# A change to a kernel

A Trainium2 kernel in Tile. Each change is traced through the code before it is run; then its result is given, and at the end why.

## The inputs

From the reference program:

~~~python
D_MODEL = 2048
BATCH = 1
SEQ = 256
DEPTH = 1
GRID_W = 64
MIX_W = D_MODEL
RWKV_W = MIX_W // 2
ATTN_W = MIX_W - RWKV_W
HEAD_DIM = 64
RWKV_HEADS = RWKV_W // HEAD_DIM
ATTN_Q_HEADS = ATTN_W // HEAD_DIM
ATTN_KV_HEADS = 4
KV_GROUPS = ATTN_Q_HEADS // ATTN_KV_HEADS
KV_W = ATTN_KV_HEADS * HEAD_DIM
DECAY_LORA = 96
AAA_LORA = 96
GATE_LORA = 256
GN_EPS = 64e-5
ROPE_THETA = 10000.0
ROPE_AXIS_DIM = HEAD_DIM // 2
Q_BLOCK = 128
NORM_EPS = 1e-6
PEER_HEADS = 8
PEER_KEY_DIM = 256
PEER_HALF = PEER_KEY_DIM // 2
N_KEYS = 128
N_EXPERTS = N_KEYS * N_KEYS
PEER_TOPK = 16
PEER_CHUNK = 128
RWKV_SPLITS = (RWKV_W, 2 * RWKV_W, 3 * RWKV_W,
               3 * RWKV_W + DECAY_LORA, 3 * RWKV_W + 2 * DECAY_LORA,
               3 * RWKV_W + 2 * DECAY_LORA + AAA_LORA, 3 * RWKV_W + 2 * DECAY_LORA + 2 * AAA_LORA)
RWKV_COLS = 3 * RWKV_W + 2 * DECAY_LORA + 2 * AAA_LORA + GATE_LORA
IN_SPLITS = (RWKV_COLS, RWKV_COLS + ATTN_W, RWKV_COLS + ATTN_W + KV_W)
def setup_inputs(seed: int = 0) -> dict:
    key = jax.random.key(seed)
    ks = jax.random.split(key, 32)
    L, D, C = DEPTH, D_MODEL, RWKV_W
    nrm = lambda k, shape, scale: jax.random.normal(k, shape, jnp.float32) * scale
    return {
        "x": nrm(ks[0], (BATCH, SEQ, D), 1.0),
        "w_in": nrm(ks[1], (L, D, IN_COLS), D ** -0.5),
        "mu_prev": jax.random.uniform(ks[2], (L, RWKV_COLS), jnp.float32, 0.0, 0.5),
        "mu_next": jax.random.uniform(ks[3], (L, RWKV_COLS), jnp.float32, 0.0, 0.5),
        "w0": jax.random.uniform(ks[4], (L, 2, C), jnp.float32, -6.0, -1.0),
        "w2": nrm(ks[5], (L, 2, DECAY_LORA, C), 0.5 * DECAY_LORA ** -0.5),
        "a0": nrm(ks[6], (L, 2, C), 0.1),
        "a2": nrm(ks[7], (L, 2, AAA_LORA, C), AAA_LORA ** -0.5),
        "g2": nrm(ks[8], (L, GATE_LORA, C), GATE_LORA ** -0.5),
        "k_k": 0.85 + nrm(ks[9], (L, C), 0.05),
        "k_a": 1.0 + nrm(ks[10], (L, C), 0.05),
        "r_k": nrm(ks[11], (L, RWKV_HEADS, HEAD_DIM), 0.1),
        "lnx_w": 1.0 + nrm(ks[12], (L, C), 0.02),
        "lnx_b": nrm(ks[13], (L, C), 0.01),
        "q_norm_w": 1.0 + nrm(ks[14], (L, HEAD_DIM), 0.02),
        "k_norm_w": 1.0 + nrm(ks[15], (L, HEAD_DIM), 0.02),
        "w_out": nrm(ks[16], (L, MIX_W, D), MIX_W ** -0.5),
        "norm1_w": 1.0 + nrm(ks[17], (L, D), 0.02),
        "norm2_w": 1.0 + nrm(ks[18], (L, D), 0.02),
        "w_pq": nrm(ks[19], (L, D, PEER_HEADS * PEER_KEY_DIM), D ** -0.5),
        "sub_keys": nrm(ks[20], (L, PEER_HEADS, 2, N_KEYS, PEER_HALF), PEER_HALF ** -0.5),
        "u_tab": nrm(ks[21], (L, N_EXPERTS, D), D ** -0.5),
        "v_tab": nrm(ks[22], (L, N_EXPERTS, D), 0.1),
        "normf_w": 1.0 + nrm(ks[23], (D,), 0.02),
    }
def setup_inputs(seed=0):
    import zlib
    import numpy as np
    out = dict(_drawn_inputs(seed))
    spreads = {}
    factors = {'w2': 5.91,
     'a0': 3.881,
     'k_k': 13.094,
     'k_a': 2.672,
     'lnx_w': 32.976,
     'lnx_b': 59.427,
     'q_norm_w': 8.0,
     'k_norm_w': 8.0,
     'norm1_w': 3.825,
     'norm2_w': 34.085,
     'normf_w': 8.29}
    for name, (base, spread) in spreads.items():
        noise = np.random.default_rng([zlib.crc32(name.encode()), seed]).standard_normal(out[name].shape)
        drawn = base * np.exp(spread * noise) if base else spread * noise
        out[name] = __import__('jax').numpy.asarray(drawn.astype(out[name].dtype))
    for name, factor in factors.items():
        out[name] = (out[name] * factor).astype(out[name].dtype)
    return out
~~~

## The kernel

This version passes the check below. Parts that the changes do not touch are left out, as marked.

~~~python
import math
import numpy as np
import concourse.bass as bass
import concourse.tile as tile
from concourse import mybir
F = mybir.dt.float32
R = mybir.dt.float32r
BF = mybir.dt.bfloat16
U32 = mybir.dt.uint32
I32 = mybir.dt.int32
AF = mybir.ActivationFunctionType
OP = mybir.AluOpType
AX = mybir.AxisListType
PSUM = bass.MemoryType.PSUM
DRAM = bass.MemoryType.DRAM
PRM = {}
_o = 0
for _n, _w in (("mp", 30), ("mn", 30), ("w0", 16), ("a0", 16), ("kk", 8), ("ka", 8), ("rk", 8),
               ("lw", 8), ("lb", 8), ("qn", 1), ("kn", 1), ("n1", 16), ("n2", 16)):
    PRM[_n] = (_o, _w)
    _o += _w
NPRM = _o
CST = {}
_o = 0
for _n, _w in (("ident", 128), ("ones", 128), ("bones", 128), ("ml", 64), ("mr", 64),
               ("md", 32), ("h01", 2), ("carry", 256), ("iota", 128)):
    CST[_n] = (_o, _w)
    _o += _w
NCST = _o
RAWB = 4
NSB = 26
AHEAD = 3
ROUTE = 21
IRATE = (3, 4)
STEP = 2000
EXPC = float(np.exp(-0.5))
def constants():
    c = np.zeros((128, NCST), np.float32)
    def put(n, v):
        o, w = CST[n]
        c[:, o:o + w] = v.reshape(128, w)
    p = np.arange(128)
    h, l = p // 64, p % 64
    j = np.arange(64)
    put("ident", np.eye(128))
    put("ones", np.ones((128, 128)))
    put("bones", (h[:, None] == h[None]).astype(float))
    put("ml", (l[:, None] < j[None]).astype(float))
    put("mr", (l[:, None] <= j[None]).astype(float))
    put("md", -(l[:, None] % 32 < np.arange(32)[None]).astype(float))
    put("h01", np.stack([l < 32, l >= 32], 1).astype(float))
    put("carry", np.tile((np.arange(256) % 64 != 0).astype(float), (128, 1)))
    rot = np.zeros((128, 128))
    for q in range(128):
        b = q % 32
        if b < 16:
            rot[q + 16, q] = -1.0
        else:
            rot[q - 16, q] = 1.0
    swp = np.zeros((128, 128))
    swp[p, (p + 64) % 128] = 1.0
    t = np.arange(256)
    inv = (np.float32(10000.0) ** (-np.arange(0, 32, 2, dtype=np.float32) / np.float32(32))).astype(np.float32)
    ang = np.zeros((128, 256), np.float32)
    for q in range(128):
        pos = (t // 64 if (q % 64) < 32 else t % 64).astype(np.float32)
        ang[q] = pos * inv[q % 16]
    put("iota", np.tile(np.arange(128.0), (128, 1)))
    return c, np.concatenate([rot, swp, np.cos(ang), np.sin(ang)], 1).astype(np.float32)
def layout(i):
# ... lines 71 to 84 left out
    def put(n, v):
        a, wd = PRM[n]
        prm[:v.shape[0], a:a + wd] = v
# ... lines 88 to 99 left out
    put("qn", np.tile(f("q_norm_w")[0], 2)[:, None])
    put("kn", np.tile(f("k_norm_w")[0], 2)[:, None])
# ... lines 102 to 106 left out
    o["l2"] = np.ascontiguousarray(l2.transpose(2, 1, 0, 3))
    o["g2"] = np.ascontiguousarray(f("g2")[0].reshape(2, 128, 4, 256).transpose(2, 1, 0, 3))
    o["wout"] = np.ascontiguousarray(f("w_out")[0].reshape(16, 128, 16, 128).transpose(2, 1, 0, 3))
    o["wpq"] = np.ascontiguousarray(f("w_pq")[0].reshape(16, 128, 16, 128).transpose(2, 1, 0, 3))
# ... lines 111 to 115 left out
class Counted:
    def __init__(self, engine):
        self.engine, self.n = engine, 0
    def __getattr__(self, name):
        f = getattr(self.engine, name)
        def run(*args, **kw):
            size = lambda x: math.prod(x.shape[1:]) if hasattr(x, "shape") else 0
            self.n += 60 + max(map(size, args[:2]))
            return f(*args, **kw)
        return run
def body(tc, a, out, dbg={}):
    nc = tc.nc
    V, S, G, T = Counted(nc.vector), nc.scalar, nc.gpsimd, nc.tensor
    open_pools = []
    def pool(name, bufs=1, space=None, side=None):
        kw = {k: v for k, v in (("space", space), ("side", side)) if v is not None}
        if space is None or space == PSUM:
            kw["reuse_waits"] = "tile"
        c = tc.tile_pool(name=name, bufs=bufs, **kw)
        p = c.__enter__()
        open_pools.append((p, c))
        return p
    def close(*ps_):
        for q in ps_:
            i = [x[0] for x in open_pools].index(q)
            open_pools.pop(i)[1].__exit__(None, None, None)
    def tap(name, t):
        if name in dbg:
            nc.sync.dma_start(dbg[name], t)
    def mm(o, l, r, start=True, stop=True):
        T.matmul(o, l, r, start=start, stop=stop, skip_group_check=True)
    def act(o, i, f=AF.Copy, **kw):
        S.activation(o, i, f, **kw)
    def tt(e, o, x, y, op):
        e.tensor_tensor(o, x, y, op=op)
    const = pool("const")
    cst = const.tile([128, NCST], F)
    prm = const.tile([128, NPRM], F)
    nc.sync.dma_start(prm, a["prm"])
    C = lambda n: cst[:, CST[n][0]:CST[n][0] + CST[n][1]]
    Pm = lambda n, j=0, w=1: prm[:, PRM[n][0] + j:PRM[n][0] + j + w]
    ident, ones, bones = C("ident"), C("ones"), C("bones")
    der = const.tile([128, 30 + 16 + 16 + 8 + 8], F)
# ... lines 159 to 170 left out
    rstdb = const.tile([128, 256], F)
    xtp = pool("xtp", side="right")
    def hole(k, shape, dt=F):
        return (xtp if k < 4 else ldp).tile(shape, dt, name=f"h{k}")
    yp = pool("yp", side="right")
    sgl = yp.tile([128, 2, 256], F)
    def mm3(ps, sH, sL, mH, mL, start, stop):
        mm(ps, sH, mH, start, False)
        mm(ps, sH, mL, False, False)
        mm(ps, sL, mH, False, stop)
    def rsqrt(pool_, o, x, n, scale, add, guard=None):
        w = pool_.tile([128, 4, n], F, name=f"rs{n}")
# ... lines 183 to 187 left out
        for it in range(3):
            tt(V, q, y, y, OP.mult)
            tt(V, q, q, h, OP.mult)
            V.scalar_tensor_tensor(o if it == 2 else y, q, 1.5, y, op0=OP.add, op1=OP.mult)
        if guard is not None:
            V.tensor_scalar(o, o, guard, None, op0=OP.min)
    def spread(p, s):
        for b in range(2):
            T.transpose(p[:, b * 128:(b + 1) * 128], s[:, b], ident)
    pp = pool("pp", 2, PSUM)
    ps = pool("ps", 1, PSUM)
    NB = {"pr": 2, "pt": 1, "pc": 3}
    def bank(tag="pr"):
        return ps.tile([128, 512], F, name=tag, bufs=NB[tag])
    def pj(w=256):
        return pp.tile([128, w], F, name="pj")
    two = lambda p: p.rearrange("p (a b) -> p a b", a=2)
    stp = pool("st2")
    todo, raws, hl = [], {}, {}
    at_ = {"load": 0, "split": 0, "use": 0}
    def load_piece():
        i = at_["load"]
        raws[i] = stp.tile([128, 8, 128], F, name="raw", bufs=RAWB)
        todo[i][0](raws[i])
        at_["load"] += 1
    def split_piece():
        i = at_["split"]
        raw = raws.pop(i)
        H = stp.tile([128, 8, 128], R, name="wH", bufs=AHEAD + 1)
        L = stp.tile([128, 8, 128], R, name="wL", bufs=AHEAD + 1)
        act(H, raw)
        tt(todo[i][2], L, raw, H.bitcast(F), OP.subtract)
        hl[i] = (H, L)
        at_["split"] += 1
    def go():
        i = at_["use"]
        while at_["load"] < min(len(todo), i + AHEAD + RAWB):
            if at_["load"] >= at_["split"] + RAWB:
                split_piece()
            load_piece()
        while at_["split"] < min(len(todo), i + AHEAD + 1):
            split_piece()
        todo[i][1](*hl.pop(i))
        at_["use"] += 1
    def from_rows(src):
        return lambda raw: nc.sync.dma_start(raw, src)
    tasks = []
    def step():
        V.n = 0
        for t in list(tasks):
            tasks.remove(t)
            if next(t, StopIteration) is not StopIteration:
                tasks.append(t)
            if V.n >= STEP:
                break
    xp, done, zs, sgl_, tl_ = {}, set(), {}, [], []
    def x_block(n, c, evict):
        def use(H, L):
            if c == 0:
                xp[n] = bank()[:, :256] if n == 24 else pj()
            for k in range(8):
                mm3(xp[n], H[:, k], L[:, k], xS[:, c + k, 0], xS[:, c + k, 1], c + k == 0, c + k == 15)
            if c:
                tasks.append(evict(n, xp.pop(n)))
        return from_rows(a["win"][n, :, c:c + 8, :]), use, V
    def shift(n, p, zs):
        z = pools.get("at2", wk).tile([128, 256], F, name="z", bufs=2)
        tt(V, z, p, rstdb, OP.mult)
        act(zs, z, AF.Identity, scale=c0[:, n:n + 1])
        yield
        V.scalar_tensor_tensor(zs[:, 1:], z[:, :-1], Pm("mp", n), zs[:, 1:], op0=OP.mult, op1=OP.add)
        V.scalar_tensor_tensor(zs[:, :-1], z[:, 1:], Pm("mn", n), zs[:, :-1], op0=OP.mult, op1=OP.add)
    def ev_lora(n, p):
        if n == 24:
            tl_.append(wk.tile([128, 4, 256], F, name="tl"))
        t = tl_[0][:, n - 24] if n < 28 else sgl[:, n - 28]
        yield from shift(n, p, t)
        yield
        if n < 26:
            act(t, t, AF.Tanh)
        if n == 27:
            done.add("tl")
        elif n > 27:
            act(t, t, AF.Tanh, scale=0.5)
            G.tensor_scalar(t, t, 0.5, 0.5, op0=OP.mult, op1=OP.add)
            done.add(n)
    def ev_unit(n, p):
        nm, u, i = "rkv"[n // 8], n % 8 // 2, n % 2
        if i == 0:
            zs[nm, u] = wk.tile([128, 2, 256], F, name="z" + nm, bufs=2)
        yield from shift(n, p, zs[nm, u][:, i])
        done.add((n,))
    def ev_attn(n, p):
        g = (n - 30) // 2
        if g not in zA:
            zA[g] = (at if g in (0, 4) else pools["at2"]).tile([128, 2, 256], F, name=f"zA{g}")
        tt(V, zA[g][:, n % 2], p, rstdb, OP.mult)
        done.add((n,))
        yield
    pv2, vA, zA, pools = [], [], {}, {}
    def v_piece(c):
        def use(H, L):
            if c == 0:
                pv2.extend(pj() for _ in range(2))
                vA.append(at.tile([128, 2, 256], F, name="vA"))
            H, L = (t.rearrange("p (a b) n -> p a (b n)", b=2) for t in (H, L))
            for k in range(4):
                kk_ = 4 * c + k
                for b in range(2):
                    s = slice(b * 128, (b + 1) * 128)
                    mm3(pv2[b], xS[:, kk_, 0, s], xS[:, kk_, 1, s], H[:, k], L[:, k], kk_ == 0, kk_ == 15)
            if c == 3:
                for b in range(2):
                    act(vA[0][:, b], pv2[b], AF.Identity, scale=rstd[:, b])
                done.add("V")
        return (lambda raw: nc.sync.dma_start(raw.rearrange("p (a b) n -> p a (b n)", b=2),
                                              a["wv"][:, 4 * c:4 * c + 4, :])), use, V
    def out_attn(n):
        def use(H, L):
            p = pj()
            for k in range(8):
                mm3(p, H[:, k], L[:, k], yS[0][:, 8 + k, 0], yS[0][:, 8 + k, 1], k == 0, k == 7)
            tasks.append(add_out([(n, p)]))
        return from_rows(a["wout"][n, :, 8:16, :]), use, V
    def add_out(ps_):
        for n, p in ps_:
            tt(V, x2(n), p, x2(n), OP.add)
        yield
    def two_rows(m, c):
        def load(raw):
            nc.sync.dma_start(raw.rearrange("p (n k) m -> p n k m", n=2),
                              a["wout"][2 * m:2 * m + 2, :, c:c + 4, :].rearrange("n p k m -> p n k m"))
        return load
    def out_scan(m):
        def use(H, L):
            o = []
            for i in range(2):
                p = pj()
                for k in range(4):
                    mm3(p, H[:, 4 * i + k], L[:, 4 * i + k], yS[0][:, k, 0], yS[0][:, k, 1], k == 0, k == 3)
                o.append((2 * m + i, p))
            tasks.append(add_out(o))
        return two_rows(m, 0), use, V
    sqs = {}
    def square_sum(n):
        for b in range(2):
            mm(pss[:, b:b + 1], sqs[n][:, b * 128:(b + 1) * 128], ones[:, 0:1], n + b == 3, n == 15)
    def late(m):
        def use(H, L):
            for i in range(2):
                n = 2 * m + i
                p = bank()[:, :256] if n % 2 else pj()
                for k in range(4):
                    mm3(p, H[:, 4 * i + k], L[:, 4 * i + k], yS[0][:, 4 + k, 0], yS[0][:, 4 + k, 1], k == 0, k == 3)
                if n:
                    rest(n - 1)
                tt(V, x2(n), p, x2(n), OP.add)
                act(hh[:, n, 0], x2(n), AF.Copy, scale=Pm("n2", n))
                if n % 4 == 0:
                    sq[0] = s2p.tile([128, 4, 256], F, name="sq", bufs=2)
                act(sq[0][:, n % 4], x2(n), AF.Square)
        return two_rows(m, 4), use, V
    def rest(n):
        V.scalar_tensor_tensor(hh[:, n, 1], x2(n), Pm("n2", n), hh[:, n, 0].bitcast(F), op0=OP.mult, op1=OP.subtract)
        if n % 4 == 3:
            sqs[n] = s2p.tile([128, 256], F, name="sm", bufs=2)
            V.tensor_reduce(sqs[n], sq[0].rearrange("p k t -> p t k"), axis=AX.X, op=OP.add)
    sq = [None]
    LOW = -3.4e38
    qs, qp = {}, {}
    def wide(p, H, L, c):
        for k in range(8):
            mm(p, H[:, k], hh[:, c + k].rearrange("p x t -> p (x t)"), c + k == 0, False)
            mm(p[:, 0:256], L[:, k], hh[:, c + k, 0], False, c + k == 15)
    def query(n, c):
        def use(H, L):
            if c == 0:
                qp[n] = bank() if n % 2 else pj(512)
            wide(qp[n], H, L, c)
            if c:
                p = qp.pop(n)
                qs[n] = s2p.tile([128, 256], F, name="q", bufs=3)
                act(qs[n], p[:, 256:512])
                tt(V, qs[n], p[:, 0:256], qs[n], OP.add)
        return from_rows(a["wpq"][n, :, c:c + 8, :]), use, G
    def top16(vo, io, x, w):
        V.max(vo[:, 0:8], x)
        V.max_index(io[:, 0:8], vo[:, 0:8], x)
        V.match_replace(w, vo[:, 0:8], x, LOW)
        V.max(vo[:, 8:16], w)
        V.max_index(io[:, 8:16], vo[:, 8:16], w)
    scs = {}
    def scores_of(n):
        p = bank("pc").rearrange("p (a b) -> p a b", b=128)
        for b in range(2):
            mm(p[:, b], qs[n][:, b * 128:(b + 1) * 128], skT[:, n])
        scs[n] = skp.tile([128, 2, 128], F, name="sc", bufs=2)
        for b in range(2):
            act(scs[n][:, b], p[:, b], AF.Copy, scale=rstd2[:, b])
    def search(n, b):
        w = skp.tile([128, 128], F, name="mr", bufs=2)
        top16(val[:, b, n], idx[:, b, n], scs[n][:, b], w)
    SX, sp = [], []
    Sb, upp = {}, {}
    def up(i, j, c, eng):
        def use(H, L):
            if c == 0:
                upp[i, j] = bank() if j else pj(512)
            p = upp[i, j]
            wide(p, H, L, c)
            if c:
                if not j:
                    Sb[i] = SX[0][:, i % NSB] if i % NSB < 16 else sp[0].tile([128, 2, 256], F, name="S")
                act(Sb[i][:, j], p[:, 256:512])
                tt(V, Sb[i][:, j], p[:, 0:256], Sb[i][:, j], OP.add)
        return from_rows(a["u"][2 * i + j, :, c:c + 8, :]), use, eng
    pd = {}
    def down(g, dc, e0, eng):
        last = g == 15 and dc == 3
        def part(b, e0, H, L):
            aH, aL = aHL[g]
            t = slice(b * 128, (b + 1) * 128)
            for e in range(2):
                mm3(pd[0][b], aH[:, e0 + e, t], aL[:, e0 + e, t], H[:, e], L[:, e], e0 + e == 0, e0 + e == 7)
        def use(H, L):
            H, L = (t.rearrange("p (e a) b -> p e (a b)", e=2) for t in (H, L))
            if e0 == 0:
                pd[0] = [bank("pc") for _ in range(2)]
            if last and e0 == 4:
                pd[1] = H, L
                return
            for b in range(2):
                if last and e0 == 6:
                    part(b, 4, *pd[1])
                part(b, e0, H, L)
                if e0 == 6:
                    o = acc[:, b, dc * 512:(dc + 1) * 512]
                    tt(V, o, pd[0][b], o, OP.add)
                    if g == 15:
                        finish(b, dc, o)
        return from_rows(a["v"][g, dc, :, e0:e0 + 2].rearrange("p e (a b) -> p (e a) b", a=4)), use, eng
    blocks = [(8, ev_unit), (9, ev_unit)] + [(n, ev_lora) for n in range(24, 28)]
    for u in range(4):
        blocks += [(b + 2 * u + i, ev_unit) for b in (8, 0, 16)[u == 0:] for i in range(2)]
    blocks += [(n, ev_attn) for n in (38, 39, 30, 31)]
    todo += [x_block(n, c, ev) for n, ev in blocks for c in (0, 8)]
    todo += [v_piece(c) for c in range(4)]
    NQ = len(todo)
    todo += [x_block(n, c, ev_attn) for n in range(32, 38) for c in (0, 8)]
    todo += [x_block(n, c, ev_lora) for n in (28, 29) for c in (0, 8)]
    NX = len(todo)
    todo += [out_attn(n) for n in range(16)]
    NA = len(todo)
    todo += [out_scan(m) for m in range(8)]
    NO = len(todo)
    todo += [late(m) for m in range(8)]
    todo += [query(n, c) for n in range(16) for c in (0, 8)]
    ups = [(i, j, c) for i in range(64) for j in range(2) for c in (0, 8)]
    eng_of = lambda: V if len(todo) % 3 == 0 else G
    for r, (i, j, c) in enumerate(ups[:4 * NSB]):
        todo.append(up(i, j, c, V if 9 <= r < ROUTE + 68 else G))
    for g in range(16):
        for dc in range(4):
            for e0 in range(0, 8, 2):
                todo.append(down(g, dc, e0, eng_of()))
        for x in ups[4 * NSB + 16 * g:4 * NSB + 16 * g + 16]:
            todo.append(up(*x, eng_of()))
    order = tc.manual_schedule(engines={mybir.EngineType.PE, mybir.EngineType.Activation, mybir.EngineType.DVE,
                                        mybir.EngineType.Pool, mybir.EngineType.SP})
    order.__enter__()
    xS = actp.tile([128, 16, 2, 256], R, name="xy")
    yB = pool("yB")
    yb = yB.tile([128, 8, 256], F, name="yb")
    pro = pool("pro", side="right")
    xrs = [pro.tile([128, 4, 256], F, name=f"xr{c}") for c in range(4)]
    def tokens(c):
        for k in range(4):
            n = 4 * c + k
            act(xS[:, n, 0], xrs[c][:, k], AF.Copy, scale=Pm("n1", n))
            V.scalar_tensor_tensor(xS[:, n, 1], xrs[c][:, k], Pm("n1", n), xS[:, n, 0].bitcast(F),
                                   op0=OP.mult, op1=OP.subtract)
    def squares(c):
        sq = pro.tile([128, 4, 256], F, name="xq", bufs=2)
        act(sq, xrs[c], AF.Square)
        sm = pro.tile([128, 256], F, name="xs", bufs=4)
        V.tensor_reduce(sm, sq.rearrange("p k t -> p t k"), axis=AX.X, op=OP.add)
        return sm
    nc.sync.dma_start(xrs[0], a["xT"][:, 0:4, :])
    load_piece()
    for c in range(1, 4):
# ... lines 478 to 487 left out
    rstd = const.tile([128, 2, 1], F)
    dr = pool("dr", 1, DRAM)
    wk = pool("wk", 1)
# ... lines 491 to 509 left out
    at = pool("at", side="right")
    go()
    step()
    def headsum(pl, sq, s1, scale, add, guard=None, bt="pr"):
        p = bank(bt)[:, :8].rearrange("p (b i h) -> p b i h", b=2, i=2)
        for b in range(2):
            for i in range(2):
                mm(p[:, b, i], sq[:, i, b * 128:(b + 1) * 128], bones[:, 0:128:64], b + i == 0, True)
        rsqrt(pl, s1, p.rearrange("p b i h -> p (b i h)"), 8, scale, add, guard)
    def headspread(s2, s1, bt="pr"):
        p = two(bank(bt))
        for i in range(2):
            for b in range(2):
                T.transpose(p[:, i, b * 128:(b + 1) * 128],
                            s2[:, 4 * b + 2 * i:4 * b + 2 * i + 2].rearrange("p h n -> p (h n)"), ident)
        return p
    def widen(pl, s1, name, bufs=1):
        s2 = pl.tile([128, 8, 64], F, name=name, bufs=bufs)
        act(s2, s1[:, :, None].to_broadcast([128, 8, 64]))
        return s2
    D2 = [dr.tile([4, 128, 4, 8, 64], F, name=f"D{u}") for u in range(4)]
    DV = [dr.tile([4, 128, 4, 64], F, name=f"V{u}") for u in range(4)]
    own = [slice(0, 64), slice(64, 128)]
    oth = own[::-1]
    Ptp = [wk.tile([128, 4, 65], F, name=f"Pt{i}") for i in range(2)]
    for i in range(2):
        V.memset(Ptp[i][:, :, 0:1], 1.0)
    def rev(t, d):
        return t[:, ::-1] if d else t
    c4 = lambda t: t.rearrange("p (c n) -> p c n", n=64)
    bc4 = lambda n, s: C(n)[s, None, :].to_broadcast([C(n)[s].shape[0], 4, C(n).shape[1]])
    ALL = slice(0, 128)
    tri, pcs, kks, ksums, los = {}, {}, {}, {}, {}
    def heads_of(u):
        if u % 2 == 0:
            k = u // 2
            tri[k] = (ldp.tile([128, 32, 32], F, name="L21", bufs=2), ldp.tile([128, 32, 32], F, name="Ld"))
            pcs[k] = ldp.tile([128, 2, 4, 4], F, name="Pc", bufs=2)
        zk = zs["k", u]
        kk = kks[u] = wk.tile([128, 2, 256], F, name="kk", bufs=2)
        kq = ksums[u] = wk.tile([128, 2, 256], F, name="ks", bufs=2)
# ... lines 551 to 554 left out
        s1 = wk.tile([128, 8], F, name="s1")
        headsum(wk, kq, s1, 1.0, 0.0, 1e12)
        yield
        s2 = kq.rearrange("p i t -> p (i t)").rearrange("p (g n) -> p g n", n=64)
# ... lines 559 to 562 left out
    def all_heads():
        for u in range(4):
            while not ((9 + 2 * u,) in done and (u < 2 or ("P", u - 2) in done)):
                yield
            yield from heads_of(u)
            yield
    def operands(u, i, d):
# ... lines 570 to 572 left out
        tile_ = lambda shape, n: wk.tile(shape, F, name=f"{n}{i}")
# ... lines 574 to 602 left out
        AK = tile_([128, 4, 3, 64], "AK")
# ... lines 604 to 652 left out
        D = D2[u][:, :, ch].rearrange("c p x n -> p c x n")
# ... lines 654 to 659 left out
    def operand_tasks():
        last = {}
        for u in range(4):
            while not (("head", u) in done and "tl" in done):
                yield
            for d in range(2):
                los[u, d] = wk.tile([96, 2, 256], F, name=f"lo{d}")
# ... lines 667 to 711 left out
    def merge(k):
        L21 = tri[k][0]
        T1, T2 = inv[k]
        for j, u in enumerate((2 * k, 2 * k + 1)):
            TT = hole(2, [128, 16, 64])
# ... lines 717 to 738 left out
            for ch in range(4):
                nc.sync.dma_start(D2[u][:, :, ch, 7].rearrange("c p n -> p c n"), TT[:, 4 * ch:4 * ch + 4])
            yield
        done.add(("M", k))
    def inverses():
        for k in range(2):
            while fin.get(2 * k + 1, 0) < 4:
                yield
            rate = IRATE[k]
            for n, _ in enumerate(inverse(k)):
                if n % rate == rate - 1:
                    yield
            yield
            yield from merge(k)
    rope = at.tile([128, 768], F, name="rope")
    nc.sync.dma_start(rope, a["rope"])
    RP = {"rot": rope[:, 0:128], "swp": rope[:, 128:256], "cos": rope[:, 256:512], "sin": rope[:, 512:768]}
    kW = at.tile([128, 2, 256], F, name="kW")
    c2 = lambda n: RP[n][:, None, :].to_broadcast([128, 2, 256])
    def qk_block(n, w):
        z = zA[n]
        q = at.tile([128, 2, 256], F, name="aq")
# ... lines 761 to 763 left out
        s1 = at.tile([128, 8], F, name="s1")
        headsum(at, q, s1, 1.0 / 64, 1e-6)
        yield
        s2 = widen(at, s1, "aq")
        yield
        tt(V, z, z, headspread(s2, s1), OP.mult)
        yield
        p = bank()
        mm(p, RP["rot"], z)
        q = at.tile([128, 2, 256], F, name="aq")
# ... lines 774 to 778 left out
    def all_qk():
        while not {(38,), (39,)} <= done:
            yield
        yield from qk_block(4, Pm("kn"))
        p = bank()
        mm(p, RP["swp"], zA[4])
        act(kW, two(p))
        yield
        for g in range(4):
            while not {(30 + 2 * g,), (31 + 2 * g,)} <= done:
                yield
            yield from qk_block(g, Pm("qn"))
            done.add(("qk", g))
    pes, pts, sms_, pys = {}, {}, {}, {}
    def scores(e):
        at2 = pools["at2"]
        g, hq = divmod(e, 4)
        i, h = divmod(hq, 2)
        s = slice(64 * h, 64 * h + 64)
        kt = (zA[4] if g % 2 == h else kW)[s, g // 2]
        if hq == 0:
            sms_[g] = at2.tile([128, 2, 4], F, name="sm", bufs=2)
# ... lines 801 to 803 left out
        mx = at2.tile([128, 2], F, name="mx", bufs=2)
        V.tensor_reduce(mx, p, axis=AX.X, op=OP.max)
        V.tensor_scalar(mx, mx, -0.125, None, op0=OP.mult)
        pes[e] = at2.tile([128, 2, 256], F, name="pe", bufs=2)
# ... lines 808 to 810 left out
    def turned(e):
        p = two(bank())
        pe = pes.pop(e)
        for sb in range(2):
            for b in range(2):
                T.transpose(p[:, sb, b * 128:(b + 1) * 128], pe[:, b, sb * 128:(sb + 1) * 128], ident)
        pts[e] = pools["at2"].tile([128, 2, 256], F, name="pt", bufs=2)
        act(pts[e], p)
    def values(e):
        g, hq = divmod(e, 4)
        if hq == 0:
            pys[g] = bank("pt").rearrange("p (b a n) -> p b a n", a=4, n=64)
        py, pt = pys[g], pts.pop(e)
        for b in range(2):
            for sb in range(2):
                mm(py[:, b, hq], pt[:, sb, b * 128:(b + 1) * 128], vA[0][:, sb, g * 64:(g + 1) * 64],
                   sb == 0, sb == 1)
        if hq == 3:
            yA[g] = zA[g].rearrange("p b (a n) -> p b a n", n=64)
            V.reciprocal(sms_[g], sms_[g])
            tt(V, yA[g], py, sms_[g][:, :, :, None].to_broadcast([128, 2, 4, 64]), OP.mult)
    yA = {}
    def attend():
        while not ("at2" in pools and "V" in done and ("qk", 0) in done):
            yield
        for e in range(18):
# ... lines 837 to 841 left out
            if e < 16:
                while ("qk", g) not in done:
                    yield
                scores(e)
            yield
    def attended():
        for g in range(4):
            while not (g in yA and yS):
                yield
            y = yA[g].rearrange("p b a n -> p b (a n)")
# ... lines 852 to 856 left out
            act(yS[0][:, s, 0], p)
            tt(V, yS[0][:, s, 1], p, yS[0][:, s, 0].bitcast(F), OP.subtract)
            yield
        done.add("A")
    QD = nc.scalar
    heads8 = [(j, ch, h) for j in range(2) for ch in range(4) for h in range(2)]
    p8 = lambda: bank("pc").rearrange("p (j c n) -> p j c n", j=2, c=4)
    def chunk_load(us, c):
        PK = [pools["ck"].tile([128, 4, 8, 64], F, name="PK", bufs=4) for _ in us]
        VV = pools["ck"].tile([128, 2, 4, 2, 64], F, name="VV", bufs=2)
        for j, u in enumerate(us):
            QD.dma_start(PK[j], D2[u][c])
            for h in range(2):
                QD.dma_start(VV[oth[h], j, :, h], DV[u][(c + h) % 4, oth[h]])
        return PK, VV
    first = {}
    def chain(k):
        us, Pc = (2 * k, 2 * k + 1), pcs[k]
        rwc = pools["rwc"]
        heads = heads8
        y = ldp.tile([128, 32, 32], F, name="L21", bufs=2)
        y = y.rearrange("p (j i a) b -> p j i (a b)", j=2, i=2).rearrange("p j i (c n) -> p j i c n", n=64)
        N = None
        nxt = first.pop(k) if k in first else chunk_load(us, 0)
        yield
        for c in range(4):
            PK, VV = nxt
            if c < 3:
                nxt = chunk_load(us, c + 1)
            elif k == 0 and ("M", 1) in done:
                first[1] = chunk_load((2, 3), 0)
            pX = p8()
            for j, ch, h in heads:
                r = ALL if c else oth[h]
                mm(pX[own[h], j, ch], PK[j][r, ch, h], VV[r, j, ch, h])
            X = rwc.tile([128, 2, 4, 64], F, name="X")
            act(X, pX)
            yield
            pY = p8()
            if c:
                for j, ch, h in heads:
                    mm(pY[own[h], j, ch], N[own[h], j, ch], PK[j][own[h], ch, 6], j + ch == 0, False)
            pU = p8()
            for j, ch, h in heads:
# ... lines 901 to 904 left out
            if c < 3:
# ... lines 906 to 908 left out
                N2 = rwc.tile([128, 2, 4, 64], F, name="N", bufs=2)
                pcb = Pc[:, :, :, c:c + 1].to_broadcast([128, 2, 4, 64])
                if c:
                    tt(V, N2, pN, N, OP.add)
                tt(V, N2, N2 if c else pN, pcb, OP.mult)
                N = N2
                for h in range(2):
                    V.tensor_copy(nxt[1][own[h], :, :, h], N[own[h]])
            for j, ch, h in heads:
                mm(pY[own[h], j, ch], VV[:, j, ch, h], PK[j][:, ch, 2 + h], not c, True)
            yf, yw = y[:, :, :, c], y[:, :, :, 3 - c, ::-1]
            if c < 2:
                act(yf, pY[:, :, 0:2])
                act(yw, pY[:, :, 2:4])
            else:
                tt(V, yf, pY[:, :, 0:2], yf, OP.add)
                tt(V, yw, pY[:, :, 2:4], yw, OP.add)
            yield
        es = [epilogue(u, y[:, j].rearrange("p a c n -> p a (c n)")) for j, u in enumerate(us)]
        for _ in es[0]:
            next(es[1], None)
            yield
        for _ in es[1]:
            pass
        done.add(("C", k))
    def epilogue(u, y):
        rwc = pools["rwc"]
        j_ = u % 2
        g2 = rwc.tile([128, 2, 256], F, name=f"g2{j_}")
        nc.sync.dma_start(g2, a["g2"][u])
        p = bank("pc")
        mm(p, bones, y)
        V.scalar_tensor_tensor(y, two(p), -1.0 / 64, y, op0=OP.mult, op1=OP.add)
        q = rwc.tile([128, 2, 256], F, name="N", bufs=2)
        act(q, y, AF.Square)
        yield
        s1 = rwc.tile([128, 8], F, name=f"s1{j_}")
        headsum(rwc, q, s1, 1.0 / 64, 64e-5, bt="pc")
        s2 = widen(rwc, s1, "N", 2)
        yield
        tt(V, y, y, headspread(s2, s1, bt="pc"), OP.mult)
        for i in range(2):
            j = 2 * u + i
            act(y[:, i], y[:, i], AF.Identity, scale=Pm("lw", j), bias=Pm("lb", j))
        while not (yS and {28, 29} <= done):
            yield
        p = bank("pc")
        for i in range(2):
            for k in range(2):
                mm(p[:, i * 256:(i + 1) * 256], g2[:, k, i * 128:(i + 1) * 128], sgl[:, k], k == 0, k == 1)
        gt = rwc.tile([128, 2, 256], F, name=f"g2{j_}")
        act(gt, two(p))
        yield
        tt(V, y, y, yb[:, 2 * u:2 * u + 2], OP.add)
        tt(V, y, y, gt, OP.mult)
        s = slice(2 * u, 2 * u + 2)
        act(yS[0][:, s, 0], y)
        tt(V, yS[0][:, s, 1], y, yS[0][:, s, 0].bitcast(F), OP.subtract)
    def chains():
        for k in range(2):
            while not (("M", k) in done and "ck" in pools):
                yield
            yield from chain(k)
    x2T = []
    x2 = lambda n: x2T[n // 4][:, n % 4]
    yS = []
    def reorder():
        while ("P", 3) not in done:
            yield
        close(wk)
        pools["at2"] = pool("at2", side="right")
        pools["rwc"] = pool("rwc", 1)
        pools["ck"] = pool("ck")
        while ("M", 1) not in done:
            yield
        for k in range(4):
            x2T.append(hole(k, [128, 4, 256]))
            nc.sync.dma_start(x2T[k], a["xT"][:, 4 * k:4 * k + 4])
    tasks += [all_heads(), operand_tasks(), bonuses(), inverses(), reorder(), all_qk(), attend(), attended(), chains()]
    slots = 0
    while at_["use"] < NO or ("C", 1) not in done:
        i = at_["use"]
        ok = i < NO
        if i == NX and not yS:
            yS.append(actp.tile([128, 16, 2, 256], R, name="xy"))
        if NX <= i < NA:
            ok = "A" in done and bool(x2T)
        elif NA <= i < NO:
            ok = ("C", 0) in done
        for u in range(2, 4):
            if 8 + 12 * u < i < NX and ("P", u - 2) not in done:
                ok = False
        if NQ < i < NX and "at2" not in pools:
            ok = False
        slots += 1
        if "at2" in pools and i < NX and slots % 2:
            ok = False
        if ok:
            go()
        step()
    close(pools["ck"], pools["rwc"], pools["at2"], at, ldp, yB)
    close(yp)
    accp = pool("accp", side="right")
    hhp = pool("hhp", side="right")
    hh = hhp.tile([128, 16, 2, 256], R, name="hh")
    tk = pool("tk", side="right")
    skp = pool("skp", side="right")
    s2p = pool("s2p", side="right")
    pss = bank("pc")
    skT = skp.tile([128, 16, 128], F, name="skT")
    val = tk.tile([128, 2, 16, 16], F, name="val")
    idx = tk.tile([128, 2, 16, 16], U32, name="idx")
    for m in range(8):
        go()
        if m in (4, 6):
            square_sum(2 * m - 5)
    nc.sync.dma_start(skT, a["sk"])
    rstd2 = const.tile([128, 2, 1], F)
    rb2 = const.tile([128, 256], F, name="rstdb")
    cds, heads = {}, []
    best = tk.tile([128, 2, 8, 16], F, name="best")
    bix = tk.tile([128, 2, 8, 16], U32, name="bix")
    def sums(h, b):
        v, w = val[:, b, 2 * h], val[:, b, 2 * h + 1]
        cd = cds[h, b] = tk.tile([128, 80], F, name="cd", bufs=3)
        act(cd[:, 0:16], w, AF.Identity, bias=v[:, 0:1])
        for i in range(1, 8):
            act(cd[:, 8 + 8 * i:16 + 8 * i], w[:, 0:8], AF.Identity, bias=v[:, i:i + 1])
        act(cd[:, 72:80], v[:, 8:16], AF.Identity, bias=w[:, 0:1])
    def second():
        for h, b in list(cds):
            w = tk.tile([128, 80], F, name="mr2", bufs=2)
            top16(best[:, b, h], bix[:, b, h], cds.pop((h, b)), w)
        if heads:
            sums(*heads.pop(0))
    def find(n, b):
        search(n, b)
        if n % 2:
            heads.append((n // 2, b))
    for n in range(16):
        go()
        second()
        if n == 0:
            rest(15)
            square_sum(11)
        if n > 2:
            find(n - 3, 1)
        go()
        second()
        if n == 0:
            square_sum(15)
            rsqrt(s2p, rstd2[:, :, 0], pss[:, 0:2], 2, 1.0 / 2048, 1e-6)
        if n == 2:
            psb = bank("pc")[:, :256]
            spread(psb, rstd2.to_broadcast([128, 2, 128]))
            act(rb2, psb)
        if n > 1:
            scores_of(n - 2)
            find(n - 2, 0)
    hk = accp.tile([128, 3, 256], F, name="hk")
    ees = [tk.tile([128, 3, 128], F, name="ee", bufs=2) for _ in range(2)]
    acc = accp.tile([128, 2, 2048], F, name="acc")
    SX.append(actp.tile([128, 16, 2, 256], F, name="xy"))
    def turn(b, c):
        p = bank("pc")
        for j in range(4):
            T.transpose(p[:, j * 128:(j + 1) * 128], x2T[c][:, j, b * 128:(b + 1) * 128], ident)
        act(acc[:, b, c * 512:(c + 1) * 512], p)
    def route(b):
        gt = ees[b][:, 2].rearrange("p (h k) -> p h k", h=8)
        tt(V, gt, best[:, b], best[:, b, :, 0:1].to_broadcast([128, 8, 16]), OP.subtract)
        act(gt, gt, AF.Exp)
        yield
        gs = tk.tile([128, 8], F, name="gs")
        V.tensor_reduce(gs, gt, axis=AX.X, op=OP.add)
        V.reciprocal(gs, gs)
        tt(V, gt, gt, gs[:, :, None].to_broadcast([128, 8, 16]), OP.mult)
        yield
        bx = bix[:, b].rearrange("p h k -> p (h k)")
        row, col = (tk.tile([128, 128], U32, name=n) for n in ("row", "col"))
        V.tensor_scalar(row, bx, 3, None, op0=OP.logical_shift_right)
        V.tensor_scalar(col, bx, 7, None, op0=OP.bitwise_and)
        mx, i0, g8 = (tk.tile([128, 128], F, name=n) for n in ("mx", "i0", "g8"))
# ... lines 1092 to 1096 left out
        ix = [tk.tile([128, 8, 16], BF, name=f"ix{x}") for x in range(2)]
        flat = lambda t: t.rearrange("p h k -> p (h k)")
        tt(V, flat(ix[0]), i0, mx, OP.add)
        tt(V, g8, g8, mx, OP.subtract)
        yield
        tt(V, flat(ix[1]), col, g8, OP.add)
        ee = ees[b]
        yield
        for x in range(2):
            oh = tk.tile([128, 8, 16, 16], BF, name="oh", bufs=2)
            tt(V, oh, ix[x][:, :, None, :].to_broadcast([128, 8, 16, 16]),
               rows[:, None].to_broadcast([128, 8, 16, 16]), OP.is_equal)
            yield
            tt(V, oh, oh, exs[b, x], OP.mult)
# ... lines 1111 to 1116 left out
    def numbers(b, x):
        exs[b, x] = tk.tile([128, 8, 16, 16], BF, name="ex", bufs=2)
        act(exs[b, x], idx[:, b].rearrange("p (h x) k -> p h x k", x=2)[:, :, x, :, None].to_broadcast([128, 8, 16, 16]))
    def route_end(b):
        p = bank("pc").rearrange("p (a b) -> p a b", b=128)
        for x in range(3):
            T.transpose(p[:, x], ees[b][:, x], ident)
        act(hk[:, :, b * 128:(b + 1) * 128], p[:, 0:3])
    rows = tk.tile([128, 16, 16], BF, name="rows")
    act(rows, C("iota")[:, 0:16, None].to_broadcast([128, 16, 16]))
    shift = tk.tile([128, 3], F, name="shift")
    for i, v in enumerate((-72.0, -1.0, 8.0)):
        G.memset(shift[:, i:i + 1], v)
    def both():
        for b in range(2):
            yield from route(b)
    parts = both()
    for r in range(ROUTE):
        go()
        second()
        if r == 0:
            find(13, 1)
            scores_of(14)
        elif r < 3:
            find(14, r - 1)
            if r == 1:
                scores_of(15)
        elif r < 5:
            find(15, r - 3)
        elif r < 7:
            numbers(0, r - 5)
        else:
            for _ in range(1 + (r % 2 or r > 15)):
                next(parts, 0)
            if r in (12, 14):
                numbers(1, r // 2 - 6)
        if r > 4 and r % 2 == 0:
            turn((r - 6) // 8, (r - 6) % 8 // 2)
        if r == 15:
# ... lines 1156 to 1166 left out
    gd = gdr.tile([16, 128, 128, 16], F, name="gd")
    oo, gcs = {}, {}
    def hot(x):
        o1 = gp.tile([128, 4, 128], F, name="o1", bufs=3)
        o2 = gp.tile([128, 4, 128], F, name="o2", bufs=3)
        tt(V, o1, C("iota")[:, None, :].to_broadcast([128, 4, 128]),
           hk[:, 0, 4 * x:4 * x + 4, None].to_broadcast([128, 4, 128]), OP.is_equal)
        for j in range(4):
            V.tensor_scalar(o2[:, j], C("iota"), hk[:, 1, 4 * x + j:4 * x + j + 1], hk[:, 2, 4 * x + j:4 * x + j + 1],
                            op0=OP.is_equal, op1=OP.mult)
        oo[x] = o1, o2
    def gate(x):
        c, q = divmod(x, 4)
        if q == 0:
            gcs[c] = gp.tile([128, 128, 16], F, name="gc", bufs=2)
        o1, o2 = oo.pop(x)
        p = bank("pc").rearrange("p (a b) -> p a b", b=128)
        for j in range(4):
            mm(p[:, j], o1[:, j], o2[:, j])
        act(gcs[c][:, :, 4 * q:4 * q + 4].rearrange("p e t -> p t e"), p)
        if q == 3:
            nc.sync.dma_start(gd[c], gcs.pop(c))
# ... lines 1189 to 1198 left out
    ss = fp.tile([128, 2, 4], F, name="ss")
    nfb = []
    gs, aHL = {}, {}
    def finish(b, c, o):
        fq = sp[0].tile([128, 512], F, name="S")
# ... lines 1204 to 1207 left out
        fo = sp[0].tile([128, 512], F, name="S")
        tt(V, fo, o, nfb[c], OP.mult)
        rf = fp.tile([128, 1], F, name=f"rf{b}")
# ... lines 1211 to 1216 left out
    def gate_load(g):
        gs[g] = [hole(2 * (g % 2) + k, [128, 8, 8, 16]) for k in range(2)]
        for k in range(2):
            nc.sync.dma_start(gs[g][k], gd[8 * k:8 * k + 8, :, 8 * g:8 * g + 8, :].rearrange("c p e t -> p c e t"))
    def norm(g, q):
        tt(V, Sb[4 * g + q], Sb[4 * g + q], rb2[:, None].to_broadcast([128, 2, 256]), OP.mult)
    def gelu(g, q):
        act(Sb[4 * g + q], Sb[4 * g + q], AF.Gelu)
    def weigh(g, q):
        s = Sb[4 * g + q]
        for k in range(2):
            sv = s[:, :, k * 128:(k + 1) * 128].rearrange("p j (c t) -> p j c t", t=16)
            tt(V, sv, sv, gs[g][k][:, :, 2 * q:2 * q + 2].rearrange("p c j t -> p j c t"), OP.mult)
    def round_(g, q):
        if q == 0:
            aHL[g] = [ep.tile([128, 8, 256], R, name=n, bufs=2) for n in ("aH", "aL")]
        act(aHL[g][0][:, 2 * q:2 * q + 2], Sb[4 * g + q])
    def remain(g, q):
        aH, aL = aHL[g]
        tt(V, aL[:, 2 * q:2 * q + 2], Sb.pop(4 * g + q), aH[:, 2 * q:2 * q + 2].bitcast(F), OP.subtract)
# ... lines 1237 to 1269 left out
    for g in range(16):
        nxt = ready(g + 1) if g < 15 else iter(())
# ... lines 1272 to 1283 left out
        if g == 10:
            for c in range(4):
                nfb.append(sp[0].tile([128, 512], F, name="S"))
# ... lines 1287 to 1290 left out
def kernel(**inputs):
    import concourse.bacc as bacc
    from concourse.bass_utils import run_bass_kernel_spmd
    arrays = layout(inputs)
    nc = bacc.Bacc("TRN2", target_bir_lowering=False, num_devices=1)
    aps = {n: nc.dram_tensor(n, v.shape, mybir.dt.from_np(v.dtype), kind="ExternalInput").ap()
           for n, v in arrays.items()}
    out = nc.dram_tensor("out", (256, 2048), F, kind="ExternalOutput").ap()
    with tile.TileContext(nc, schedule_with_timeline_sim=True) as tc:
        body(tc, aps, out)
    r = run_bass_kernel_spmd(nc, [arrays], core_ids=[0])
    return r.results[0]["out"].reshape(1, 256, 2048)
~~~

## The check

Each version is built for the chip and then run in the instruction-level simulator with its race detector on. The run must end, and the outputs must be finite and agree with the reference within bounds. A version can fail by a data race, a semaphore race, a deadlock, NaN or inf, wrong values, a read of memory that it has not written, or a refusal by the build. The simulator fills memory that was never written with NaN and refuses most reads of bytes that still belong to an earlier tile. Tile gives a tile its slot at its first write; tiles of one tag take their slots in the order in which the code first writes them, while other ready work may be reordered; a deadlock over slots is found when the kernel is built.

## Change 1, to the kernel above

~~~diff
--- before.py
+++ after.py
@@ -204,37 +204,55 @@
     two = lambda p: p.rearrange("p (a b) -> p a b", a=2)
     stp = pool("st2")
     todo, raws, hl = [], {}, {}
-    at_ = {"load": 0, "split": 0, "use": 0}
+    at_ = {"load": 0, "split": 0, "rest": 0, "use": 0}
     def load_piece():
         i = at_["load"]
         raws[i] = stp.tile([128, 8, 128], F, name="raw", bufs=RAWB)
         todo[i][0](raws[i])
         at_["load"] += 1
-    def split_piece():
+    def round_piece():
         i = at_["split"]
-        raw = raws.pop(i)
         H = stp.tile([128, 8, 128], R, name="wH", bufs=AHEAD + 1)
         L = stp.tile([128, 8, 128], R, name="wL", bufs=AHEAD + 1)
-        act(H, raw)
-        tt(todo[i][2], L, raw, H.bitcast(F), OP.subtract)
+        act(H, raws[i])
         hl[i] = (H, L)
         at_["split"] += 1
-    def go():
+    def rest_pieces():
+        while at_["rest"] < at_["split"]:
+            i = at_["rest"]
+            H, L = hl[i]
+            tt(todo[i][2], L, raws.pop(i), H.bitcast(F), OP.subtract)
+            at_["rest"] += 1
+    def split_piece():
+        round_piece()
+        rest_pieces()
+    def go(late=False):
         i = at_["use"]
         while at_["load"] < min(len(todo), i + AHEAD + RAWB):
             if at_["load"] >= at_["split"] + RAWB:
                 split_piece()
             load_piece()
         while at_["split"] < min(len(todo), i + AHEAD + 1):
-            split_piece()
+            round_piece()
+        if not late:
+            rest_pieces()
         todo[i][1](*hl.pop(i))
         at_["use"] += 1
     def from_rows(src):
         return lambda raw: nc.sync.dma_start(raw, src)
-    tasks = []
-    def step():
+    tasks, ends = [], []
+    def step(late=False):
+        now = list(ends)
+        ends.clear()
         V.n = 0
+        for t in now:
+            next(t)
+        if late:
+            go(True)
+        tasks.extend(now)
         for t in list(tasks):
+            if t in now:
+                continue
             tasks.remove(t)
             if next(t, StopIteration) is not StopIteration:
                 tasks.append(t)
@@ -248,7 +266,7 @@
             for k in range(8):
                 mm3(xp[n], H[:, k], L[:, k], xS[:, c + k, 0], xS[:, c + k, 1], c + k == 0, c + k == 15)
             if c:
-                tasks.append(evict(n, xp.pop(n)))
+                ends.append(evict(n, xp.pop(n)))
         return from_rows(a["win"][n, :, c:c + 8, :]), use, V
     def shift(n, p, zs):
         z = pools.get("at2", wk).tile([128, 256], F, name="z", bufs=2)
@@ -307,7 +325,7 @@
             p = pj()
             for k in range(8):
                 mm3(p, H[:, k], L[:, k], yS[0][:, 8 + k, 0], yS[0][:, 8 + k, 1], k == 0, k == 7)
-            tasks.append(add_out([(n, p)]))
+            ends.append(add_out([(n, p)]))
         return from_rows(a["wout"][n, :, 8:16, :]), use, V
     def add_out(ps_):
         for n, p in ps_:
@@ -326,7 +344,7 @@
                 for k in range(4):
                     mm3(p, H[:, 4 * i + k], L[:, 4 * i + k], yS[0][:, k, 0], yS[0][:, k, 1], k == 0, k == 3)
                 o.append((2 * m + i, p))
-            tasks.append(add_out(o))
+            ends.append(add_out(o))
         return two_rows(m, 0), use, V
     sqs = {}
     def square_sum(n):
@@ -1003,9 +1021,8 @@
         slots += 1
         if "at2" in pools and i < NX and slots % 2:
             ok = False
-        if ok:
-            go()
-        step()
+        step(ok)
+        rest_pieces()
     close(pools["ck"], pools["rwc"], pools["at2"], at, ldp, yB)
     close(yp)
     accp = pool("accp", side="right")
~~~

### Trace

1. Hunks in order.
- `at_` gains `"rest"`. `split_piece` becomes `round_piece` (ScalarE writes `wH`) plus `rest_pieces` (V or G writes `wL`, pops `raws`). `go(late)` may omit the `wL` subtractions.
- `tasks, ends = [], []`. `step(late)` runs the first part of each entry in `ends`, then optionally `go(True)`, then the other tasks.
- `x_block`, `out_attn` and `out_scan` put their eviction generator in `ends` instead of `tasks`. PSUM tag `pj` (2 slots) and the one `bank()` for n = 24 are affected.
- The main loop's `if ok: go()` and `step()` become `step(ok)` and `rest_pieces()`.

2. Is `wL` of a piece written before its matmuls? On entry to `go(True)` at use i, the previous go rounded through i+2 and the loop's `rest_pieces()` wrote the same pieces. So `load` = i+6, `split` = `rest` = i+3. For i = 40: piece 46 is loaded, piece 43 is rounded, piece 40 is used, and `wL` of 43 is written after the step. Piece 43 is used three trips later. When `load` reaches `split + RAWB`, `split_piece` calls `rest_pieces`, so nothing stays unwritten there. Later direct `go()` calls have late False and subtract before use. Every L read follows its write.

3. Do slots of `raw`, `wH` and `wL` hold? Loading piece 46 takes the slot of raw 42, whose subtraction was emitted in the previous trip by `rest_pieces()`. `wH` of 43 takes the slot of 39, used in the previous trip. `wL` of 43 is first written after use 40, with 39 long consumed. `raws.pop(i)` happens once, in `rest_pieces`. No reader is left behind by the new order.

4. Can `next(t)` without a default raise StopIteration? `shift` yields after its `act`; `ev_unit` and `ev_lora` reach that yield or an earlier one. `ev_attn` yields at its end, and `add_out` yields after its loop. Each first `next` therefore returns. `ev_lora` for n ≥ 28 yields first inside `shift`, which has then read p. Every first part contains the PSUM read.

5. `pj` has two slots. A product made in trip s is now read at the start of trip s+1, by `for t in now: next(t)`, before `go(True)` writes another `pj`. For `out_scan` both slots are filled in trip s and read before the next pair. For `v_piece(0)`, block 31's product is read first, then two are taken. The reader on VectorE precedes the new writer in program order, so no cycle arises here.

6. n = 24 takes a `pr` bank and holds it from c = 0 to its eviction. Could `heads_of` need both `pr` slots meanwhile? The trip after c = 0 already ran tasks with this bank held, and `headsum` and `headspread` sit on opposite sides of a yield, each with its reader in the same part (the reader of `headspread` is partly left out). One remaining slot serves them one at a time, slots being taken from free ones. The lines of `heads_of` are partly left out, so this stays a small open risk.

7. Pools: `shift` takes z from `at2` or `wk`. `wk` closes once `("P", 3)` is done, which needs all units evicted; pieces 69 to 83 wait for `at2` through `NQ < i < NX`. `ev_attn` for g = 1..3 runs its first part after piece 69 or later, so `pools["at2"]` exists. These closes agree with the delayed eviction.

8. Who consumes the last entry in `ends`? Counts: 32 blocks give 64 pieces, four V pieces give NQ = 68, NX = 68 + 12 + 4 = 84, NA = 100, NO = 108. The loop is `while at_["use"] < NO or ("C", 1) not in done`. At use 107, `step(True)` first runs the `add_out` of piece 106, then `go(True)` runs `out_scan(7)`, which does `ends.append(add_out(o))` for n = 14, 15. `tasks.extend(now)` does not include it. It runs only if another `step` follows. Formerly `go()` preceded `step()`, so that task was in the list of the same trip.

9. After the loop come `close(...)` and eight `go()` calls for `late`; no `step` follows and nothing empties `ends`. So the question is whether `("C", 1)` is already done when use reaches 108.

10. After attention, live tasks are `chains` and spent evictions. An `add_out` pair counts 2·(60+256) = 632 on V, below STEP = 2000, so the first task runs and spent ones cost nothing; `chains` moves once per trip. `chain(1)` has printed yields: one, then two in each of four chunks, then three from the epilogue, 12 in all; left-out lines may add one per chunk, giving about 16.

11. Against this, out_attn and out_scan need 16 + 8 = 24 trips after `"A"` and `x2T`. `x2T` waits for `("M", 1)`, as does `chain(1)`. So where M1 is the gate, C1 comes roughly 17 trips later and use 108 about 25 later. Where M1 is early, `chain(0)`'s epilogue waits only for `{28, 29} <= done`, a few trips past use 84; `"A"` needs four more passes of `attended` after `yS`, also made at use 84. Then C1 falls near 84's trip plus 20 to 30, the last out_scan near that trip plus 29 or more.

12. The reverse order is possible: if C0 is late enough that use stands at 100 waiting on `("C", 0) in done`, eight out_scan trips finish before `chain(1)` does, and a further step runs the last `add_out`. The lengths of `inverse`, `merge`, `attend` and `chain` are partly left out, so the order is likely, not certain.

13. Consequence when C1 is first: x2(14) and x2(15) never receive the first half of the scan's output product. `late(7)` adds only its own half, and `hh`, the squares and `acc` follow. All memory was written by the `x2T` DMA and earlier adds, so values are finite and wrong in 256 of 2048 channels, with knock-on in routing. The two unread `pj` tiles are simply released.

14. Weighing: steps 2 to 5 and 7 closed; step 6 is small. The dropped `add_out` is the leading fault, dependent on which end condition falls last; the counts favour use 108 falling last. The forecast is wrong values; if C1 falls last, the version should pass.

Verdict before the run: it gives wrong values (chance of passing: 40 in 100).

### Result

The version deadlocked.

~~~text
DeadlockException: Deadlock detected!
Tile z_410 (needed by I-411, InstTensorTensor from kernel.py::124) is waiting for a slot of tag 'z' (without tag= or offset=, a tile's tag is its name) of pool 'wk' (bufs=2); all of that tag's slots are held by z_366, z_369.
Tile raw_473 (needed by I-474, InstDMACopy from kernel.py::242) is waiting for a slot of tag 'raw' (without tag= or offset=, a tile's tag is its name) of pool 'st2' (bufs=4); all of that tag's slots are held by raw_277, raw_330, raw_379, raw_432.
If the tiles on a line above must be live at the same time, raise bufs= for their tag or give some of them another tag.
  line 1316, in kernel: with tile.TileContext(nc, schedule_with_timeline_sim=True) as tc:
~~~

## Trying a fix

z_410 is wanted by the `tt` at line 124, likely `tt(V, z, p, rstdb, OP.mult)`. Both `z` slots of `wk` are held by z_366 and z_369, three numbers apart, likely two first parts run in one `step`. Their last readers are the two `V.scalar_tensor_tensor` lines after the yield of `shift`. `tasks.extend(now)` queues that part and `if t in now` skips it, while the next `for t in now: next(t)` puts a third product ahead of it on VectorE. The old queue kept older second parts first. VectorE then stops, so raw_277 is never subtracted and raw_473 waits. A repair must finish `shift` before another first part. Running the second part right after `go(True)` does so whatever STEP cuts off. Separately, the last entry of `ends` (step 8) needs a step before `close`.

~~~diff
--- before.py
+++ after.py
@@ -250,5 +250,7 @@
         if late:
             go(True)
-        tasks.extend(now)
+        for t in now:
+            if next(t, StopIteration) is not StopIteration:
+                tasks.append(t)
         for t in list(tasks):
             if t in now:
@@ -1024,4 +1026,6 @@
         step(ok)
         rest_pieces()
+    if ends:
+        step()
     close(pools["ck"], pools["rwc"], pools["at2"], at, ldp, yB)
     close(yp)
~~~

Each `step` now emits both last readers of every `z` before it returns, so at most the entries of one `now` hold slots, two where the message shows two. PSUM reads still precede `go(True)`. The closing `step()` runs the last `add_out` before its pools close. `ev_lora` keeps only its Tanh part in `tasks`. The remaining risk is another slot order in left-out lines, since `done` marks come earlier and the budget of V is spent differently. Chance of passing: 80 in 100.

The patched version passed the check.

The run confirms that the deadlock is gone; the patched version was not run on a chip. The patch cures the slot fault and keeps the early PSUM reads. It gives up spreading second parts of `shift` over later trips. The closing `step()` was not tested alone. `before its pools close` is false: `add_out` uses `pj` and `x2T`, which that `close` leaves open. `only its Tanh part` is false: `done` marks and `G.tensor_scalar` wait there too. `A repair must finish `shift` before another first part` is too strict, and the patch does not do it: with two entries in `now`, both first parts still run before either second part, and the two `z` slots suffice. Two first parts in one step was a guess from the numbers in the message; the `go()` and `step()` calls before the loop are partly left out.

## Why change 1 failed

Where the part of a task that takes a slot and the part that frees one run on the same engine, the first may be emitted ahead of the queue only if a slot of that tag is unused or the part that frees one is already emitted, because `tc.manual_schedule` keeps each engine in the order of the code. Before the change a single FIFO `tasks` saw to that.

A second rule holds for the end of the loop: a list that the next `step` drains needs one more `step` before its results are read, here before the `go()` calls of `late`. No run shows whether an entry was left there.

On a chip. The build stops while the instructions are being ordered, so no program exists and nothing reaches a chip.

The trace in hindsight. Step 5 went wrong: "The reader on VectorE precedes the new writer in program order, so no cycle arises here." It followed the freeing of `pj` but not what that reader writes: `tt(V, z, p, rstdb, OP.mult)` needs a `z` slot. Step 3 counted `raw`, `wH` and `wL` only, and step 7 named the pool of `z` without counting its slots. Step 4 walked the same first parts and checked only for StopIteration and for the PSUM read. Step 14 then closed steps 2 to 5 and held that the version should pass if C1 falls last, which is false: the build deadlocks on `z` whatever that order is.

The printed code shows the risk: `bufs=2`, `next(t)` for all of `now` ahead of the `tasks` loop, and second parts left in `tasks` for a later step.

The fault of steps 8 to 13, a last `add_out` left in `ends`, was never reached by the failing build. It stays possible in that text; the patched version runs `step()` after the loop if `ends` holds anything.

To carry over. When a change moves the first part of a two-part task ahead of the queue that holds older second parts, count every tile the first part writes that the second part frees, against `bufs`, along the in-order engine.
